# A change to a kernel

A Trainium2 kernel in raw Bass. Each change is traced through the code before it is run; then its result is given, and at the end why.

## The inputs

From the reference program:

~~~python
D_MODEL = 2048
BATCH = 1
SEQ = 256
DEPTH = 1
CHUNK = 64
N_MEM = 256
POOL_WINDOWS = (2, 4, 8, 16)
POOL_GROUPS = len(POOL_WINDOWS)
POOL_WIDTH = D_MODEL
POOL_GROUP_DIM = POOL_WIDTH // POOL_GROUPS
SSD_EXPAND = 2
SSD_INNER = SSD_EXPAND * D_MODEL
SSD_HEAD_DIM = 64
SSD_HEADS = SSD_INNER // SSD_HEAD_DIM
SSD_GROUPS = 8
SSD_STATE = 128
SSD_CONV = 4
SSD_CONV_DIM = SSD_INNER + 2 * SSD_GROUPS * SSD_STATE
N_BRANCH = 2
IN_COLS = POOL_WIDTH + SSD_INNER + SSD_CONV_DIM + SSD_HEADS + N_BRANCH * D_MODEL
X_HEADS = 4
X_HEAD_DIM = 128
X_WIDTH = X_HEADS * X_HEAD_DIM
D_FF = 5632
EPS = 1e-6
kernel_name = "hybrid_pool_ssd_macaron_sandwich_block"
~~~

The reference program's inputs, by name, type and shape:

~~~text
x: float32 [1, 256, 2048]
mem: float32 [1, 256, 2048]
ffn1_pre_g: float32 [1, 2048]
ffn1_w1: float32 [1, 2048, 5632]
ffn1_w3: float32 [1, 2048, 5632]
ffn1_w2: float32 [1, 5632, 2048]
ffn1_post_g: float32 [1, 2048]
mix_pre_g: float32 [1, 2048]
w_in: float32 [1, 2048, 16448]
b_gate: float32 [1, 4096]
pool_w: float32 [1, 4, 512, 512]
pool_scale: float32 [1, 2048]
w_pool_out: float32 [1, 2048, 2048]
conv_w: float32 [1, 4, 6144]
conv_b: float32 [1, 6144]
dt_bias: float32 [1, 64]
a_log: float32 [1, 64]
d_skip: float32 [1, 64]
ssd_norm_g: float32 [1, 4096]
w_ssd_out: float32 [1, 4096, 2048]
w_mix_out: float32 [1, 2048, 2048]
mix_post_g: float32 [1, 2048]
xattn_pre_g: float32 [1, 2048]
mem_norm_g: float32 [1, 2048]
w_q: float32 [1, 2048, 512]
w_k: float32 [1, 2048, 512]
w_v: float32 [1, 2048, 512]
w_xo: float32 [1, 512, 2048]
xattn_post_g: float32 [1, 2048]
ffn2_pre_g: float32 [1, 2048]
ffn2_w1: float32 [1, 2048, 5632]
ffn2_w3: float32 [1, 2048, 5632]
ffn2_w2: float32 [1, 5632, 2048]
ffn2_post_g: float32 [1, 2048]
~~~

## The kernel

This version passes the check below. Parts that the changes do not touch are left out, as marked.

~~~python
from contextlib import ExitStack
import concourse.bass as bass
from concourse import mybir
ALU = mybir.AluOpType
ACT = mybir.ActivationFunctionType
F32 = mybir.dt.float32
F32R = mybir.dt.float32r
BF16 = mybir.dt.bfloat16
AX = mybir.AxisListType
P = 128
RING = 4
AHEAD = 3
CK = 2
NCOL = 512
EPS = 1e-6
# ... lines 16 to 18 left out
X_HEADS = 4
KB = 1024
BASE = 16512
def hybrid_block(nc, x, mem, ffn1_pre_g, ffn1_w1, ffn1_w3, ffn1_w2, ffn1_post_g, mix_pre_g, w_in, b_gate,
# ... lines 23 to 26 left out
    _, S, D = x.shape
    DFF = ffn1_w1.shape[2]
    INNER = w_ssd_out.shape[1]
    CONV = conv_w.shape[2]
    HEADS = dt_bias.shape[1]
    GROUPS = (CONV - INNER) // 2 // P
    HPG = HEADS // GROUPS
    T = S // P
    KD = D // P
    M = NCOL // P
    NJ = D // NCOL
    NP = DFF // NCOL
    CD = KD // CK
# ... lines 40 to 83 left out
    def first(name):
        return jobs[name][1]
    def end(name):
        return jobs[name][1] + jobs[name][2]
    def slot(name):
        return jobs[name][0] % 2
# ... lines 90 to 94 left out
    areas = {0: [], 1: []}
    for q in range(4):
        areas[q % 2].append(("pre0", q))
# ... lines 98 to 103 stand in the diff
    areas[0] += [("merged", j) for j in range(NJ)] + [("mem", q) for q in range(4)]
    for q in range(4):
        areas[q % 2].append(("pre2", q))
# ... lines 107 to 111 left out
    def use(k, name):
        return areas[k].index(name) + 1
# ... lines 114 to 117 left out
    with ExitStack() as ctx:
        def at(name, kb, shape, dt=F32):
            return nc.alloc_sbuf_tensor_at(name, shape, dt, offset=BASE + int(kb * KB))
# ... lines 121 to 123 left out
        res = at("res", 48, [P, T, D])
        uh = at("uh", 64, [P, KD, S], F32R)
        ul = at("ul", 80, [P, KD, S], F32R)
        hidh = at("hidh", 96, [P, DFF // P, S], F32R)
        hidl = at("hidl", 140, [P, DFF // P, S], F32R)
        silu_g = at("silu_g", 184, [P, T, NCOL])
        hid = at("hid", 188, [P, T, NCOL])
        F = at("F", 184, [P, T, D])
# ... lines 132 to 135 left out
        pool_x = at("pool_x", 148, [P, M, S])
        win_a = at("win_a", 152, [P, M, S])
        win_b = at("win_b", 156, [P, M, S])
# ... lines 139 to 144 stand in the diff
        cT = at("cT", 144, [P, M, S])
        E = at("E", 140, [P, HPG, 3 * P])
        csb = at("csb", 152, [P, HPG, T, P])
        xc = at("xc", 160, [P, M, S])
        X = at("X", 164, [P, T, NCOL])
# ... lines 150 to 158 stand in the diff
        dtb_bc = at("dtb_bc", 172, [P, HEADS])
        alog_bc = at("alog_bc", 172.25, [P, HEADS])
        dt_rows = at("dt_rows", 172.5, [HEADS, S])
        ynh = at("ynh", 128, [P, INNER // P, S], F32R)
        ynl = at("ynl", 96, [P, INNER // P, S], F32R)
        sig_b = at("sig_b", 160, [P, T, D])
# ... lines 165 to 169 left out
        V = at("V", 148, [P, T, NCOL])
        qT = at("qT", 152, [P, M, S])
        prob = at("prob", 156, [P, T, X_HEADS, S])
# ... lines 173 to 175 left out
        smax = at("smax", 180, [P, 4, T * X_HEADS])
        row_bc = at("row_bc", 200, [P, 2, NCOL])
        d_bc = at("d_bc", 204, [P, HEADS])
        ident = at("ident", 204.5, [P, P])
        tri = at("tri", 205, [P, P])
# ... lines 181 to 193 stand in the diff
        A = ctx.enter_context(nc.psum_tensor("A", [P, 2, T, NCOL], F32))
        def tok(s):
            return J[:, s]
        def feat(s):
            return J[:, s].rearrange("p t (a n) -> p (t a) n", n=S)
        def area(k):
            return A[:, k].rearrange("p t (a n) -> p (t a) n", n=S)
        cs_dram = nc.dram_tensor("cs_dram", [T, HEADS, P], F32).ap()
        def sem(name):
            return ctx.enter_context(nc.semaphore(name))
# ... lines 204 to 208 left out
        evacuated = [sem("evacuated0"), sem("evacuated1")]
        row_loaded = [sem("row_loaded0"), sem("row_loaded1")]
        t_ready = [sem("t_ready0"), sem("t_ready1")]
        t_high = [sem("t_high0"), sem("t_high1")]
        t_moved = [sem("t_moved0"), sem("t_moved1")]
# ... lines 214 to 220 left out
        res_ready = sem("res_ready")
        res_squares = sem("res_squares")
        var_ready = sem("var_ready")
        root_ready = sem("root_ready")
        normed = sem("normed")
        step = sem("step")
        mix_loaded = sem("mix_loaded")
        pooled_ready = sem("pooled_ready")
# ... lines 229 to 231 left out
        gate_biased = sem("gate_biased")
        gate_ready = sem("gate_ready")
        dt_step = sem("dt_step")
        dt_func = sem("dt_func")
# ... lines 236 to 253 left out
        max_ready = sem("max_ready")
# ... lines 255 to 401 left out
        def _(pe):
# ... lines 403 to 413 left out
            def token_chunks(name, xh, xl, ks, last_k, i=None, per=0, before=None):
                o = tok(slot(name))
                for k in ks:
# ... lines 417 to 419 left out
                    for kk in range(CK):
                        for t in range(T):
# ... lines 422 to 424 left out
                            mm = nc.tensor.matmul(o[:, t], a, wl[:, r, kk], start=False,
                                                  stop=(k == last_k and kk == CK - 1))
                    mm.then_inc(used, 1)
            def feature_chunks(name, xh, xl, ks, last_k, i=None, per=0, before=None):
                o = feat(slot(name))
                for k in ks:
                    if before is not None:
                        before(k)
                    r = take(i, per)
                    for kk in range(CK):
                        a, b = xh[:, k * CK + kk], xl[:, k * CK + kk]
                        for m in range(M):
                            h, l = wh[:, r, kk, m * P:(m + 1) * P], wl[:, r, kk, m * P:(m + 1) * P]
                            nc.tensor.matmul(o[:, m], h, b, start=(k == 0 and kk == 0 and m % 2 == 0), stop=False,
                                             skip_group_check=True)
                            nc.tensor.matmul(o[:, m], h, a, start=False, stop=False, skip_group_check=True)
                            mm = nc.tensor.matmul(o[:, m], l, a, start=False,
                                                  stop=(k == last_k and kk == CK - 1), skip_group_check=True)
                    mm.then_inc(used, 1)
            def claim_area(k, name, i=None, per=1):
                n = use(k, name) - 1
                if n >= 1:
                    pe.wait_ge(t_moved[k], lin(n, i, per))
            def turn(k, src):
                o = area(k)
                for m in range(M):
# ... lines 451 to 467 stand in the diff
                        pe.wait_ge(x_loaded[q], 16)
                    else:
                        pe.wait_ge(res_ready, updates_before(n) + T * (q + 1))
                    claim_area(q % 2, (f"pre{n}", q))
                    turn(q % 2, res[:, :, q * NCOL:(q + 1) * NCOL])
            def pre_wait(n):
                def before(k):
                    if k % 2 == 0:
                        q = k // 2
                        pe.wait_ge(t_moved[q % 2], use(q % 2, (f"pre{n}", q)))
                return before
# ... lines 479 to 484 left out
            def ffn(f):
# ... lines 486 to 489 left out
                def pair(i=None):
# ... lines 491 to 495 left out
                    before = pre_wait(n) if i is None else None
# ... lines 497 to 513 left out
                with pe.Fori(0, NJ // 2) as i:
                    chunk[0] = first(("down", f, 0))
                    for o in range(2):
                        claim(("down", f, o), i)
                        token_chunks(("down", f, o), hidh, hidl, range(CF - 2), CF - 1, i, 2 * CF)
                        pe.wait_ge(t_moved[0], use(0, ("hidden", f, NP - 1)))
# ... lines 520 to 524 left out
            nc.tensor.transpose(J[:, 0, 0, 0:KD], rows[0:KD, 0, :], ident[0:KD, 0:KD]).then_inc(cols_ready, 1)
            turn_res(0, (1,))
# ... lines 527 to 536 stand in the diff
            wdh = wh[:, r].rearrange("p k n -> p (k n)").rearrange("p (k n) -> p k n", n=HEADS)
            wdl = wl[:, r].rearrange("p k n -> p (k n)").rearrange("p (k n) -> p k n", n=HEADS)
            for k in range(KD):
                nc.tensor.matmul(o, wdh[:, k], ul[:, k], start=(k == 0), stop=False)
                nc.tensor.matmul(o, wdh[:, k], uh[:, k], start=False, stop=False)
                mm = nc.tensor.matmul(o, wdl[:, k], uh[:, k], start=False, stop=(k == KD - 1))
            mm.then_inc(used, 1)
# ... lines 544 to 548 left out
            pe.wait_ge(evacuated[slot("dt")], moved("dt"))
# ... lines 550 to 577 left out
            def cb(half, pair):
                pe.wait_ge(bc_silu, 2 * half + 2)
                claim_area(1, ("cb", 2 * half + pair))
                for q in range(2):
                    m = 2 * pair + q
                    nc.tensor.matmul(A[:, 1, q, 0:S], bT[:, m, 0:P], cT[:, m, :], start=True, stop=True)
                    mm = nc.tensor.matmul(A[:, 1, q, S:S + P], bT[:, m, P:S], cT[:, m, P:S], start=True, stop=True)
# ... lines 585 to 596 left out
            def group(i=None):
# ... lines 598 to 621 left out
                for h in range(HPG):
# ... lines 623 to 625 left out
                    mm = nc.tensor.matmul(A[:, 1, 1, c], E[:, h, 2 * P:3 * P], Xdt[:, 1, c], start=False, stop=True)
# ... lines 627 to 648 left out
            for j in range(NJ):
                claim(("mix_out", j))
                if j == 0:
                    pe.wait_ge(t_moved[0], use(0, ("merged", NJ - 2)))
                for k in range(CD):
                    if j == 0 and k == 3:
                        turn_merged(NJ - 1)
                    if j == 0 and k == CD - 2:
                        pe.wait_ge(t_moved[0], use(0, ("merged", NJ - 1)))
                    if (j, k) in ((1, 3), (1, 6), (2, 1), (2, 4)):
                        q = ((1, 3), (1, 6), (2, 1), (2, 4)).index((j, k))
                        pe.wait_ge(mem_normed, T)
                        claim_area(0, ("mem", q))
                        turn(0, memx[:, :, q * NCOL:(q + 1) * NCOL])
                    token_chunks(("mix_out", j), uh, ul, range(k, k + 1), CD - 1)
# ... lines 664 to 674 stand in the diff
            pe.wait_ge(evacuated[slot("k")], moved("k"))
            pe.wait_ge(evacuated[slot("q")], moved("q"))
            for t in range(T):
                claim_area(t, f"score{t}")
                for h in range(X_HEADS):
                    mm = nc.tensor.matmul(area(t)[:, h], qT[:, h, t * P:(t + 1) * P], kT[:, h], start=True, stop=True)
                mm.then_inc(t_ready[t], 1)
            token_chunks("v", memh, meml, range(1, 7), CD - 1)
            pe.wait_ge(probs_scaled, T)
            for mt in range(T):
# ... lines 685 to 688 left out
                tr.then_inc(t_ready[mt], 1)
# ... lines 690 to 694 left out
            for h in range(X_HEADS):
                if h == X_HEADS // 2:
                    pe.wait_ge(evacuated[slot("v")], moved("v"))
                for mt in range(T):
                    mm = nc.tensor.matmul(feat(slot("attend"))[:, h], V[:, mt, h * P:(h + 1) * P], probT[:, mt, h],
# ... lines 700 to 712 left out
        def _(act):
            at_chunk = [0]
            act.dma_start(rows[0:KD, 0, :], ffn1_pre_g[0].rearrange("(b p) -> b p", p=P)).then_inc(first_row_loaded, 16)
            def advance(i=None, per=0):
                c = at_chunk[0] + AHEAD
                at_chunk[0] += 1
                if c < NCH:
                    r = c % RING
                    act.wait_ge(loaded[r], lin(16 * (c // RING + 1), i, 16 * per // RING))
                    if i is not None or c >= RING:
                        act.wait_ge(used, lin(c - RING + 1, i, per))
                    nc.scalar.activation(wh[:, r], raw[:, r], ACT.Copy).then_inc(high, 1)
            def to(n, i=None, per=0):
                assert at_chunk[0] <= n, (at_chunk[0], n)
                while at_chunk[0] < n:
                    advance(i, per)
            def done(i=None, per=0):
                act.wait_ge(used, lin(at_chunk[0], i, per))
# ... lines 731 to 733 left out
            roots = [0]
# ... lines 735 to 739 left out
            def next_root(ap=slice(0, T)):
                roots[0] += 1
                root(roots[0], None, ap)
# ... lines 743 to 747 left out
            def split_area(k, name, gain, dst):
                act.wait_ge(t_ready[k], use(k, name))
# ... lines 750 to 753 left out
            def pre_high(n, q):
                split_area(q % 2, (f"pre{n}", q), G_COL[f"pre{n}"] + q * M, uh[:, q * M:(q + 1) * M])
            def res_square(n, t):
                if n == 0:
                    for q in range(4):
                        act.wait_ge(x_loaded[q], 16)
# ... lines 760 to 776 stand in the diff
                first_splits(1)
                pre_high(n, 1)
                first_splits(2)
                advance()
                pre_high(n, 2)
                advance()
                pre_high(n, 3)
                advance()
                for t in range(T):
                    res_square(n, t)
                next_root()
            def ffn(f):
                def silu(i=None):
                    done(i, 2 * CD)
# ... lines 791 to 799 stand in the diff
                    dst = hidh[:, j * M:(j + 1) * M] if i is None else hidh[:, bass.ds(i * M, M)]
                    nc.scalar.activation(dst, area(0), ACT.Copy).then_inc(t_high[0], 1)
                c0 = first(("gate", f, 0))
# ... lines 803 to 818 left out
                if f == 0:
                    with act.Fori(0, NJ // 2) as i:
                        at_chunk[0] = d0
                        for o in range(2):
                            to(d0 + (o + 1) * CF, i, 2 * CF)
                            done(i, 2 * CF)
                            before = names[number(("down", f, o)) - 1]
                            act.wait_ge(evacuated[slot(before)], i + moved(before))
                            for t in range(T):
                                sq = nc.scalar.activation(A[:, 1, t], tok(slot(("down", f, o)))[:, t], ACT.Square,
                                                          accum_out=ssq_job[:, t, bass.ds(i * 2 + o, 1)])
# ... lines 830 to 837 left out
            fetch_root(0)
            act.wait_ge(cols_ready, 2)
# ... lines 840 to 864 stand in the diff
                    act.wait_ge(used, end(f"pw{g - 1}"))
                nc.scalar.activation(poolh[:], win_a[:], ACT.Copy).then_inc(pooled_high, 1)
            def pool_mixed(g):
                to(end(f"pw{g}"))
                done()
                for m in range(M):
                    c = PS_COL + g * M + m
                    a = nc.scalar.activation(mixh[:, g * M + m], feat(slot(f"pw{g}"))[:, m], ACT.Copy, scale=cols[:, c:c + 1])
# ... lines 873 to 887 stand in the diff
            def conv_silu(name, dst, n, i=None, per=0):
                act.wait_ge(evacuated[slot(name)], lin(moved(name), i, 1))
                nc.scalar.activation(dst, dst, ACT.Silu).then_inc(n, 1)
            pool_mixed(3)
            c0 = first(("gate_a", 0))
            with act.Fori(0, NJ) as j:
                at_chunk[0] = c0
                to(c0 + CD + 1, j, 2 * CD)
                act.wait_ge(gate_biased, j + 1)
                nc.scalar.activation(sig_a[:], sig_a[:], ACT.Sigmoid).then_inc(gate_ready, 1)
# ... lines 898 to 905 left out
            def finish_square(g0, i=None):
                act.wait_ge(gated, lin(g0 + 1, i, 1))
                for t in range(T):
                    sq = nc.scalar.activation(zs[:, t], yb[:, t], ACT.Square, accum_out=ssq_res[:, t:t + 1])
                sq.then_inc(y_squares, 1)
            def finish_z(g0, i=None):
# ... lines 912 to 918 stand in the diff
                    if i is None:
                        dst, sc = yn[:, g0 * M + m], cols[:, NG_COL + g0 * M + m:NG_COL + g0 * M + m + 1]
# ... lines 921 to 924 left out
                a.then_inc(t_moved[0], 1)
# ... lines 926 to 987 left out
            for t in range(T):
                if t >= 1:
                    act.wait_ge(mem_squares, t)
                nc.scalar.activation(mem_junk[:], memx[:, t], ACT.Square, accum_out=ssq_res[:, t:t + 1]).then_inc(mem_squares, 1)
# ... lines 992 to 999 left out
                    to(first(("mix_out", jj)) + k)
                    split_area(0, ("mem", q), G_COL["mem"] + q * M, memh[:, q * M:(q + 1) * M])
# ... lines 1002 to 1013 stand in the diff
            to(end("k"))
            done()
            nc.scalar.activation(kT[:], feat(slot("k")), ACT.Copy).then_inc(evacuated[slot("k")], 1)
            to(end("k") + 2)
            pre_high(2, 2)
            pre_high(2, 3)
            to(end("q"))
# ... lines 1021 to 1032 stand in the diff
            to(first("v") + 7)
            for mt in range(T):
                act.wait_ge(t_ready[mt], use(mt, f"probT{mt}"))
                nc.scalar.activation(probT[:, mt], area(mt), ACT.Copy).then_inc(t_moved[mt], 1)
            to(end("v"))
            done()
            nc.scalar.activation(V[:, :, 0:2 * P], tok(slot("v"))[:, :, 0:2 * P], ACT.Copy).then_inc(v_moved, 1)
            nc.scalar.activation(V[:, :, 2 * P:], tok(slot("v"))[:, :, 2 * P:], ACT.Copy).then_inc(evacuated[slot("v")], 1)
            for b in range(2):
                act.wait_ge(attended, b + 1)
                nc.scalar.activation(oh[:, 2 * b:2 * b + 2], feat(slot("attend"))[:, 2 * b:2 * b + 2], ACT.Copy).then_inc(o_high, 1)
# ... lines 1044 to 1055 left out
        def _(dve):
            at_chunk = [0]
            steps = [0]
            loop = [None, 0]
            def link(ins):
                steps[0] += 1
                ins.then_inc(step, 1)
                dve.wait_ge(step, lin(steps[0], *loop))
            def advance(i=None, per=0):
                c = at_chunk[0] + AHEAD
                at_chunk[0] += 1
                if c < NCH:
                    r = c % RING
                    dve.wait_ge(high, lin(c + 1, i, per))
                    nc.vector.tensor_tensor(wl[:, r], raw[:, r], wh[:, r].bitcast(F32), ALU.subtract).then_inc(low, 1)
            def to(n, i=None, per=0):
                assert at_chunk[0] <= n, (at_chunk[0], n)
                while at_chunk[0] < n:
                    advance(i, per)
            def done(i=None, per=0):
                dve.wait_ge(used, lin(at_chunk[0], i, per))
# ... lines 1077 to 1079 left out
            roots = [0]
            def inv_root(total, n_elem, ap=slice(0, T)):
                roots[0] += 1
                nc.vector.tensor_scalar(sv[:, ap], total, 1.0 / n_elem, EPS, ALU.mult, ALU.add).then_inc(var_ready, 1)
                dve.wait_ge(root_ready, roots[0])
                link(nc.vector.reciprocal(sr[:, ap], ss[:, ap]))
# ... lines 1086 to 1092 left out
            def gain_product(name, i, col):
                row_wait(name, i)
                nc.vector.tensor_tensor(F[:, :, col], tok(slot(name)),
                                        row_bc[:, slot(name)].unsqueeze(1).to_broadcast([P, T, NCOL]),
                                        ALU.mult).then_inc(evacuated[slot(name)], 1)
            def post_var(factor):
                link(nc.vector.tensor_reduce(ssum, ssq_job, AX.X, ALU.add))
                f = factor ** -2
                nc.vector.tensor_scalar(sv, ssum, f / D, f * EPS, ALU.mult, ALU.add).then_inc(var_ready, 1)
            def update(n, t, c):
                nc.vector.scalar_tensor_tensor(out=res[:, t, c], in0=F[:, t, c], scalar=sr[:, t:t + 1], in1=res[:, t, c],
                                               op0=ALU.mult, op1=ALU.add).then_inc(res_ready, 1)
            def post_norm(n, last_name, pause=lambda: None, between=lambda q: None):
                if n != 3:
                    dve.wait_ge(evacuated[slot(last_name)], moved(last_name))
                roots[0] += 1
                dve.wait_ge(root_ready, roots[0])
                link(nc.vector.reciprocal(sr, ss))
# ... lines 1111 to 1128 stand in the diff
                        dve.wait_ge(t_high[k], high_use(k, name) - 1 + m // 2)
                    l = nc.vector.scalar_tensor_tensor(out=dst[:, m], in0=area(k)[:, m], scalar=cols[:, gain + m:gain + m + 1],
                                                       in1=hi[:, m].bitcast(F32), op0=ALU.mult, op1=ALU.subtract)
# ... lines 1132 to 1148 stand in the diff
                        first_splits(q)
                        pre_low(n, q)
                    first_splits(2)
                advance()
                pre_low(n, 2)
                advance()
                pre_low(n, 3)
                if n == 0:
# ... lines 1157 to 1167 stand in the diff
                def hidden_low(i=None, j=0):
                    dve.wait_ge(t_high[0], lin(high_use(0, ("hidden", f, j)), i, 1))
                    sl = slice(j * M, (j + 1) * M) if i is None else bass.ds(i * M, M)
                    nc.vector.tensor_tensor(hidl[:, sl], area(0), hidh[:, sl].bitcast(F32), ALU.subtract).then_inc(t_moved[0], 1)
                def pair(i=None):
# ... lines 1173 to 1175 left out
                    if i is not None:
                        hidden_low(i - 1)
                    to(c0 + 2 * CD, i, 2 * CD)
# ... lines 1179 to 1185 stand in the diff
                with dve.Fori(1, NP) as j:
                    pair(j)
                at_chunk[0] = first(("down", f, 0))
# ... lines 1189 to 1197 left out
                else:
                    for j in range(NJ):
                        to(end(("down", f, j)))
                        gained(("down", f, j), 3 * NJ + j + 1, col=slice(j * NCOL, (j + 1) * NCOL),
                               last=0.5 if j == NJ - 1 else None)
            dve.wait_ge(cols_ready, 1)
# ... lines 1204 to 1214 stand in the diff
                dve.wait_ge(step, steps[0])
                src = pool_x
                for n in range(g + 1):
# ... lines 1218 to 1225 left out
                nc.vector.tensor_tensor(win_a[:], win_b[:], pool_x[:], ALU.subtract).then_inc(pooled_ready, 1)
# ... lines 1227 to 1229 left out
            def pool_mixed(g):
                to(end(f"pw{g}"))
                dve.wait_ge(pw_high, g + 1)
                for m in range(M):
                    c = PS_COL + g * M + m
                    l = nc.vector.scalar_tensor_tensor(out=mixl[:, g * M + m], in0=feat(slot(f"pw{g}"))[:, m],
                                                       scalar=cols[:, c:c + 1], in1=mixh[:, g * M + m].bitcast(F32),
                                                       op0=ALU.mult, op1=ALU.subtract)
                l.then_inc(evacuated[slot(f"pw{g}")], 1)
            def conv(name, dst, blk, i=None, per=0, blk_per=0, pause=True):
# ... lines 1240 to 1245 stand in the diff
                for m in range(M):
                    l = nc.vector.tensor_scalar(dst[:, m], o[:, m], col(TAPS - 1, m), col(None, m), ALU.mult, ALU.add)
                link(l)
                for sh in range(1, TAPS):
# ... lines 1250 to 1252 left out
                    if sh < TAPS - 1:
                        link(l)
                    else:
# ... lines 1256 to 1271 stand in the diff
            dve.wait_ge(dt_func, 3)
            nc.vector.tensor_scalar(ab, ex, 1.0, None, ALU.add).then_inc(dt_step, 1)
            dve.wait_ge(dt_step, 1)
            dve.wait_ge(dt_func, 4)
# ... lines 1276 to 1283 left out
            nc.vector.scalar_tensor_tensor(out=av, in0=dtv, scalar=-1.0, in1=small[:, EA].unsqueeze(1).to_broadcast([P, T, HEADS]),
                                           op0=ALU.mult, op1=ALU.mult).then_inc(a_ready, 1)
# ... lines 1286 to 1311 left out
            with dve.Fori(0, NJ) as j:
                at_chunk[0] = c0
                loop[0] = j
                loop[1] = 0
# ... lines 1316 to 1324 stand in the diff
                done(j, 2 * CD)
                dve.wait_ge(gate_ready, j + 1)
                nc.vector.tensor_tensor(F[:, :, bass.ds(j * NCOL, NCOL)], tok(slot(("pool_out", 0))), sig_a[:],
                                        ALU.mult).then_inc(merged, 1)
                dve.wait_ge(merged, j + 1)
                dve.sem_inc(evacuated[slot(("pool_out", 0))], 1)
# ... lines 1331 to 1334 left out
            def cb_masked(half, pair):
                dve.wait_ge(t_ready[1], use(1, ("cb", 2 * half + pair)))
# ... lines 1337 to 1351 left out
            def finish_gate(g0, i=None):
                dve.wait_ge(t_ready[1], lin(use(1, ("Y", g0)), i, 1))
                nc.vector.tensor_tensor(yb[:], A[:, 1], yb[:], ALU.add).then_inc(t_moved[1], 1)
                dve.wait_ge(t_moved[1], lin(use(1, ("Y", g0)), i, 1))
                dve.wait_ge(evacuated[slot(("z", 0))], lin(moved(("z", g0)), i, 1))
                nc.vector.tensor_tensor(yb[:], yb[:], zs[:], ALU.mult).then_inc(gated, 1)
            def finish_var(g0, i=None):
                dve.wait_ge(y_squares, lin(g0 + 1, i, 1))
                nc.vector.tensor_scalar(sv, ssq_res, 1.0 / WG, EPS, ALU.mult, ALU.add).then_inc(var_ready, 1)
            def finish_scale(g0, i=None):
                dve.wait_ge(root_ready, lin(g_root + g0 + 1, i, 1))
                link(nc.vector.reciprocal(sr, ss))
                for t in range(T):
# ... lines 1365 to 1377 stand in the diff
                    dve.wait_ge(t_moved[1], use(1, ("cb", 1)))
                    conv("C1", cT, INNER // P + GROUPS + M)
                else:
# ... lines 1381 to 1406 left out
                nc.vector.tensor_tensor(E[:], E[:], c.to_broadcast([P, HPG, 3 * P]), ALU.mult).then_inc(w_ready, 1)
                to(c0 + CD + 6, i, per)
                dve.wait_ge(t_moved[0], lin(use(0, ("xT", 0)), i, 2))
                dt_sl = slice(0, HPG) if i is None else bass.ds(i * HPG, HPG)
                nc.vector.tensor_tensor(heads(Xdt[:]), heads(X[:]), small[:, DTV:DTV + T, dt_sl].unsqueeze(3).to_broadcast([P, T, HPG, HEAD_DIM]),
                                        ALU.mult).then_inc(xdt_ready, 1)
                link(nc.vector.tensor_tensor(heads(yb[:]), heads(X[:]),
# ... lines 1414 to 1424 stand in the diff
            at_chunk[0] = c0
            to(c0 + 1)
            finish_gate(GROUPS - 1)
# ... lines 1428 to 1434 left out
                                        ynh[:, b * M:(b + 1) * M].bitcast(F32), ALU.subtract).then_inc(yn_low, 1)
            for j in range(NJ):
                name = ("gate_b", j)
# ... lines 1438 to 1445 stand in the diff
                    for b in range(3 * j, min(3 * j + 3, GROUPS)):
                        to(end(name) + 2 + b - 3 * j)
                        yn_split(b)
            def merged_low(j):
                dve.wait_ge(t_high[0], high_use(0, ("merged", j)))
                nc.vector.tensor_tensor(ul[:, j * M:(j + 1) * M], area(0), uh[:, j * M:(j + 1) * M].bitcast(F32),
                                        ALU.subtract).then_inc(t_moved[0], 1)
            for j in range(NJ):
# ... lines 1454 to 1462 left out
                nc.vector.tensor_tensor(sg, tok(slot(name)), sg, ALU.mult).then_inc(evacuated[slot(name)], 1)
                dve.wait_ge(evacuated[slot(name)], moved(name))
                nc.vector.tensor_tensor(Fj, Fj, sg, ALU.add).then_inc(merged, 1)
# ... lines 1466 to 1470 left out
            for t in range(T):
                nc.vector.tensor_scalar(memx[:, t], memx[:, t], sr[:, t:t + 1], None, ALU.mult).then_inc(mem_normed, 1)
            for j in range(NJ):
                to(end(("mix_out", j)))
                gained(("mix_out", j), NJ + j + 1, col=slice(j * NCOL, (j + 1) * NCOL), last=1.0 if j == NJ - 1 else None)
                for jj, k, q in {0: ((1, 3, 0), (1, 6, 1)), 1: ((2, 1, 2), (2, 4, 3))}.get(j, ()):
# ... lines 1477 to 1483 stand in the diff
            to(end("k") + 2)
# ... lines 1485 to 1496 stand in the diff
                n = slice(t * X_HEADS, (t + 1) * X_HEADS)
                dve.wait_ge(probs, t + 1)
                dve.sem_inc(t_moved[t], 1)
                link(nc.vector.reciprocal(smax[:, 3, n], smax[:, 2, n]))
                nc.vector.tensor_tensor(prob[:, t], prob[:, t], smax[:, 3, n].unsqueeze(2).to_broadcast([P, X_HEADS, S]),
                                        ALU.mult).then_inc(probs_scaled, 1)
            to(end("v"))
            for b in range(2):
# ... lines 1505 to 1507 left out
                o.then_inc((o_low, evacuated[slot("attend")])[b], 1)
# ... lines 1509 to 1546 left out
~~~

## The check

Each version is built for the chip and then run in the instruction-level simulator with its race detector on. The run must end, and the outputs must be finite and agree with the reference within bounds. A version can fail by a data race, a semaphore race, a deadlock, NaN or inf, wrong values, a read of memory that it has not written, or a refusal by the build. The simulator fills memory that was never written with NaN and refuses most reads of bytes that still belong to an earlier tile. The race detector takes semaphore waits and drains, with what follows from them, as order. Queue order serves between TensorE's matmuls and transposes, except in the row-tile case below; on another engine it does not order a compute instruction's write after an earlier compute instruction's read, whatever the distance. It also counts as data races, when nothing orders them, two engines on one PSUM bank and 32-partition quadrant, reads included; two matmuls from different row tiles of one tiling mode into one bank and quadrant; and two Pool instructions in which different Q7 cores both read or both write the same 16 partitions, the cores being counted from each operand's start partition. A wait on an engine's compute instruction covers its earlier compute instructions. Most reads of SBUF or PSUM bytes last written under another tensor's name are refused, padding included.

## Change 1, to the kernel above

~~~diff
--- before.py
+++ after.py
@@ -98,6 +98,7 @@
     areas[0] += [("hidden", 0, j) for j in range(NP)]
     for q in range(4):
         areas[q % 2].append(("pre1", q))
+    areas[0] += ["rbc"]
     areas[1] += ["dt", "cs", "csT", ("cb", 0), ("cb", 1), ("cb", 2), ("cb", 3)] + [("Y", g) for g in range(GROUPS)]
     for g in range(GROUPS):
         areas[0] += [("xT", g), ("yT", g)]
@@ -139,6 +140,7 @@
         sig_a = at("sig_a", 160, [P, T, NCOL])
         invc = at("invc", 164, [P, 4, S])
         diag = at("diag", 156, [P, T, P])
+        ones = at("ones", 157, [P, P])
         yn = at("yn", 96, [P, INNER // P, S])
         cbm = at("cbm", 128, [P, GROUPS, 3 * P])
         bT = at("bT", 140, [P, M, S])
@@ -150,9 +152,11 @@
         Xdt = at("Xdt", 168, [P, T, NCOL])
         zs = at("zs", 172, [P, T, NCOL])
         yb = at("yb", 176, [P, T, NCOL])
-        small = at("small", 180, [P, 16, HEADS])
-        DTR, AB, EX, LG, DTV, AV, CS, REM = 0, 2, 4, 6, 8, 10, 12, 14
-        EA = 15
+        rbc = at("rbc", 180, [P, S])
+        small = at("small", 181, [P, 8, HEADS])
+        DTV, AV, CS, REM, EA = 0, 2, 4, 6, 7
+        dtw = at("dtw", 184, [P, 8, HEADS])
+        DTR, AB, EX, LG = 0, 2, 4, 6
         cst = at("cst", 168, [P, P])
         upper = at("upper", 169, [P, P])
         rows = at("rows", 168, [P, 4, P])
@@ -181,13 +185,12 @@
         cols = at("cols", 205.5, [P, 368])
         stat = at("stat", 206.9375, [P, 32])
         ssq_job = stat[:, 0:8].rearrange("p (t j) -> p t j", t=T)
-        ssum, sv, ss, sr, ssq_res, sr_ffn = (stat[:, 8 + 2 * i:10 + 2 * i] for i in range(6))
-        ssq_half = stat[:, 20:24].rearrange("p (t h) -> p t h", t=T)
-        UPDATES = {1: 2 * T, 2: 2 * T, 3: NJ * T, 4: 2 * T}
+        ssum, sv, ss, sr, ssq_res, sr_u, sr_q = (stat[:, 8 + 2 * i:10 + 2 * i] for i in range(7))
+        UPDATES = {1: NJ * T, 2: NJ * T, 3: NJ * T, 4: 2 * T}
         def updates_before(n):
             return sum(UPDATES[b] for b in UPDATES if b < n)
         def squares_before(n):
-            return (0, T, 3 * T, 5 * T)[n]
+            return n * T
         G_COL = {"pre0": 0, "pre1": KD, "pre2": 2 * KD, "pre3": 3 * KD, "mem": 4 * KD}
         PS_COL, NG_COL, CW_COL, CB_COL = 5 * KD, 6 * KD, 8 * KD, 8 * KD + 192
         J = ctx.enter_context(nc.psum_tensor("J", [P, 2, T, NCOL], F32))
@@ -451,17 +454,6 @@
                     for t in range(T):
                         tr = nc.tensor.transpose(o[:, m, t * P:(t + 1) * P], src[:, t, m * P:(m + 1) * P], ident[:])
                 tr.then_inc(t_ready[k], 1)
-            def turn_pre(n, qs):
-                for q in qs:
-                    claim_area(q % 2, (f"pre{n}", q))
-                    for t in range(T):
-                        pe.wait_ge(normed, 1 + T * (n - 1) + t + 1)
-                        for m in range(M):
-                            c = slice(q * NCOL + m * P, q * NCOL + (m + 1) * P)
-                            mm = nc.tensor.matmul(area(q % 2)[:, m, t * P:(t + 1) * P], res[:, t, c], diag[:, t],
-                                                  start=True, stop=True, skip_group_check=True)
-                        if t == T - 1:
-                            mm.then_inc(t_ready[q % 2], 1)
             def turn_res(n, qs):
                 for q in qs:
                     if n == 0:
@@ -527,10 +519,14 @@
             pe.wait_ge(cols_ready, 2)
             ffn(0)
             claim("pin0")
-            turn_pre(1, (0, 1))
+            turn_res(1, (0, 1))
             feature_chunks("pin0", uh, ul, range(0, 2), CD - 1, before=pre_wait(1))
-            turn_pre(1, (2, 3))
-            feature_chunks("pin0", uh, ul, range(2, CD), CD - 1, before=pre_wait(1))
+            turn_res(1, (2, 3))
+            feature_chunks("pin0", uh, ul, range(2, 7), CD - 1, before=pre_wait(1))
+            pe.wait_ge(normed, 2)
+            claim_area(0, "rbc")
+            nc.tensor.matmul(A[:, 0, 0, 0:S], ones[:], diag[:].rearrange("p t n -> p (t n)"), start=True, stop=True).then_inc(t_ready[0], 1)
+            feature_chunks("pin0", uh, ul, range(7, CD), CD - 1, before=pre_wait(1))
             claim("dt")
             r = take()
             o = J[0:HEADS, slot("dt"), 0, 0:S]
@@ -664,11 +660,11 @@
             pe.wait_ge(t_moved[0], use(0, ("mem", 3)))
             claim("k")
             feature_chunks("k", memh, meml, range(0, 7), CD - 1)
-            turn_pre(2, (0, 1))
+            turn_res(2, (0, 1))
             feature_chunks("k", memh, meml, range(7, CD), CD - 1)
             claim("q")
             feature_chunks("q", uh, ul, range(0, 2), CD - 1, before=pre_wait(2))
-            turn_pre(2, (2, 3))
+            turn_res(2, (2, 3))
             feature_chunks("q", uh, ul, range(2, CD), CD - 1, before=pre_wait(2))
             claim("v")
             token_chunks("v", memh, meml, range(0, 1), CD - 1)
@@ -760,17 +756,6 @@
                 else:
                     act.wait_ge(res_ready, updates_before(n + 1))
                 nc.scalar.activation(F[:, t], res[:, t], ACT.Square, accum_out=ssq_res[:, t:t + 1]).then_inc(res_squares, 1)
-            def half_square(n, t, h):
-                act.wait_ge(res_ready, updates_before(n) + 2 * t + h + 1)
-                c = slice(h * D // 2, (h + 1) * D // 2)
-                nc.scalar.activation(F[:, t, c], res[:, t, c], ACT.Square, accum_out=ssq_half[:, t, h:h + 1]).then_inc(res_squares, 1)
-            def pre_norm(n):
-                for t in range(T):
-                    for h in range(2):
-                        half_square(n, t, h)
-                    next_root(slice(t, t + 1))
-                for q in range(4):
-                    pre_high(n, q)
             def pre_norm_behind(n, first_splits=lambda r: None):
                 first_splits(0)
                 pre_high(n, 0)
@@ -791,9 +776,9 @@
                     if i is not None:
                         act.wait_ge(evacuated[slot(("up", f, 0))], lin(moved(("up", f, 0)), i - 1, 1))
                     if i is None:
-                        act.wait_ge(normed, {0: 1, 1: 2 * T + 2}[f])
+                        act.wait_ge(normed, {0: 1, 1: 4}[f])
                     for t in range(T):
-                        a = nc.scalar.activation(silu_g[:, t], tok(slot(("gate", f, 0)))[:, t], ACT.Silu, scale=sr_ffn[:, t:t + 1])
+                        a = nc.scalar.activation(silu_g[:, t], tok(slot(("gate", f, 0)))[:, t], ACT.Silu, scale=sr_u[:, t:t + 1])
                     a.then_inc(evacuated[slot(("gate", f, 0))], 1)
                 def hidden_high(i=None, j=0):
                     act.wait_ge(t_ready[0], lin(use(0, ("hidden", f, j)), i, 1))
@@ -840,25 +825,17 @@
             pre_norm_behind(0, first_split)
             ffn(0)
             next_root()
-            pre_norm(1)
-            to(end("pin0"))
-            done()
-            nc.scalar.activation(pool_x[:], feat(slot("pin0")), ACT.Copy).then_inc(evacuated[slot("pin0")], 1)
+            pre_norm_behind(1)
             to(end("dt") + 2)
             act.wait_ge(mix_loaded, 64)
             nc.scalar.activation(small[:, EA], alog_bc[:], ACT.Exp).then_inc(dt_func, 1)
             act.wait_ge(t_moved[1], use(1, "dt"))
-            nc.scalar.activation(small[:, EX:EX + T], small[:, DTR:DTR + T], ACT.Abs).then_inc(dt_func, 1)
+            nc.scalar.activation(dtw[:, EX:EX + T], dtw[:, DTR:DTR + T], ACT.Abs).then_inc(dt_func, 1)
             act.wait_ge(dt_func, 2)
-            nc.scalar.activation(small[:, EX:EX + T], small[:, EX:EX + T], ACT.Exp, scale=-1.0).then_inc(dt_func, 1)
+            nc.scalar.activation(dtw[:, EX:EX + T], dtw[:, EX:EX + T], ACT.Exp, scale=-1.0).then_inc(dt_func, 1)
             to(end("dt") + 3)
             act.wait_ge(dt_step, 1)
-            nc.scalar.activation(small[:, LG:LG + T], small[:, AB:AB + T], ACT.Ln).then_inc(dt_func, 1)
-            def pool_in(g):
-                to(end(f"pin{g}"))
-                done()
-                act.wait_ge(pooled_ready, g)
-                nc.scalar.activation(pool_x[:], feat(slot(f"pin{g}")), ACT.Copy).then_inc(evacuated[slot(f"pin{g}")], 1)
+            nc.scalar.activation(dtw[:, LG:LG + T], dtw[:, AB:AB + T], ACT.Ln).then_inc(dt_func, 1)
             def pool_high(g):
                 act.wait_ge(pooled_ready, g + 1)
                 if g >= 1:
@@ -873,15 +850,12 @@
                 a.then_inc(pw_high, 1)
             to(end("dt") + 3)
             pool_high(0)
-            pool_in(1)
             pool_mixed(0)
             to(end("pw0") + 3)
             pool_high(1)
-            pool_in(2)
             pool_mixed(1)
             to(end("pw1") + 3)
             pool_high(2)
-            pool_in(3)
             pool_mixed(2)
             to(end("pw2") + 3)
             pool_high(3)
@@ -912,7 +886,9 @@
                 act.wait_ge(used, lin(end(("z", g0)), i, 2 * CD))
                 if i is not None or g0 >= 1:
                     act.wait_ge(root_ready, lin(g_root + g0, i, 1))
-                nc.scalar.activation(zs[:], tok(slot(("z", 0))), ACT.Silu).then_inc(evacuated[slot(("z", 0))], 1)
+                for t in range(T):
+                    a = nc.scalar.activation(zs[:, t], tok(slot(("z", 0)))[:, t], ACT.Silu, scale=sr_u[:, t:t + 1])
+                a.then_inc(evacuated[slot(("z", 0))], 1)
             def finish_y(g0, i=None):
                 act.wait_ge(t_ready[0], lin(use(0, ("yT", g0)), i, 2))
                 for m in range(M):
@@ -1002,12 +978,9 @@
             next_root()
             advance()
             for t in range(T):
-                for h in range(2):
-                    advance()
-                    half_square(2, t, h)
-            for t in range(T):
-                next_root(slice(t, t + 1))
                 advance()
+                res_square(2, t)
+            next_root()
             to(first("k") + 7)
             pre_high(2, 0)
             pre_high(2, 1)
@@ -1021,12 +994,11 @@
             done()
             nc.scalar.activation(qT[:], feat(slot("q")), ACT.Copy).then_inc(evacuated[slot("q")], 1)
             to(first("v") + 2)
-            scale = float(P) ** -0.5
             for t in range(T):
                 act.wait_ge(max_ready, t + 1)
                 for h in range(X_HEADS):
                     n = t * X_HEADS + h
-                    e = nc.scalar.activation(prob[:, t, h], area(t)[:, h], ACT.Exp, bias=smax[:, 1, n:n + 1], scale=scale,
+                    e = nc.scalar.activation(prob[:, t, h], area(t)[:, h], ACT.Exp, bias=smax[:, 1, n:n + 1], scale=sr_q[:, t:t + 1],
                                              accum_out=smax[:, 2, n:n + 1])
                 e.then_inc(probs, 1)
                 advance()
@@ -1111,18 +1083,19 @@
                 pause()
                 if UPDATES[n] == NJ * T:
                     for q in range(NJ):
-                        if q == NJ - 1:
+                        if n == 3 and q == NJ - 1:
                             gain_product(last_name, None, slice(q * NCOL, (q + 1) * NCOL))
                             dve.wait_ge(evacuated[slot(last_name)], moved(last_name))
                         for t in range(T):
                             update(n, t, slice(q * NCOL, (q + 1) * NCOL))
+                        if q == 1:
+                            pause()
                         if q >= NJ - 2:
                             between(q - (NJ - 2))
                 else:
                     for t in range(T):
                         for q in range(2):
                             update(n, t, slice(q * D // 2, (q + 1) * D // 2))
-                            pause()
             def low_area(k, name, gain, hi, dst):
                 for m in range(M):
                     if m % 2 == 0:
@@ -1132,17 +1105,11 @@
                 l.then_inc(t_moved[k], 1)
             def pre_low(n, q):
                 low_area(q % 2, (f"pre{n}", q), G_COL[f"pre{n}"] + q * M, uh[:, q * M:(q + 1) * M], ul[:, q * M:(q + 1) * M])
-            def pre_scale(n, pause=lambda: None):
-                for t in range(T):
-                    dve.wait_ge(res_squares, squares_before(n) + 2 * (t + 1))
-                    link(nc.vector.tensor_tensor(ssq_res[:, t:t + 1], ssq_half[:, t, 0:1], ssq_half[:, t, 1:2], ALU.add))
-                    inv_root(ssq_res[:, t:t + 1], D, ap=slice(t, t + 1))
-                    nc.vector.tensor_scalar(diag[:, t], ident[:], sr[:, t:t + 1], None, ALU.mult).then_inc(normed, 1)
-                    pause()
-            def pre_norm(n):
-                pre_scale(n)
-                for q in range(4):
-                    pre_low(n, q)
+            def pre_root(n):
+                dve.wait_ge(res_squares, squares_before(n) + T)
+                roots[0] += 1
+                nc.vector.tensor_scalar(sv, ssq_res, 1.0 / D, EPS, ALU.mult, ALU.add).then_inc(var_ready, 1)
+                dve.wait_ge(root_ready, roots[0])
             def pre_norm_behind(n, first_splits=lambda r: None):
                 if n == 0:
                     for q in range(2):
@@ -1157,11 +1124,14 @@
                     dve.wait_ge(cols_ready, 3)
                     nc.vector.tensor_copy(cols[:, KD:], J[:, 1, 0, KD:368]).then_inc(cols_ready, 1)
                 advance()
-                dve.wait_ge(res_squares, squares_before(n) + T)
-                roots[0] += 1
-                nc.vector.tensor_scalar(sv, ssq_res, 1.0 / D, EPS, ALU.mult, ALU.add).then_inc(var_ready, 1)
-                dve.wait_ge(root_ready, roots[0])
-                nc.vector.reciprocal(sr_ffn, ss).then_inc(normed, 1)
+                pre_root(n)
+                if n != 1:
+                    nc.vector.reciprocal(sr_u, ss).then_inc(normed, 1)
+                else:
+                    link(nc.vector.reciprocal(sr_u, ss))
+                    for t in range(T):
+                        d = nc.vector.tensor_scalar(diag[:, t], ident[:], sr_u[:, t:t + 1], None, ALU.mult)
+                    d.then_inc(normed, 1)
             def ffn(f):
                 c0 = first(("gate", f, 0))
                 g, u = ("gate", f, 0), ("up", f, 0)
@@ -1179,7 +1149,7 @@
                     done(i, 2 * CD)
                     dve.wait_ge(evacuated[slot(g)], lin(moved(g), i, 1))
                     for t in range(T):
-                        h = nc.vector.scalar_tensor_tensor(out=hid[:, t], in0=tok(slot(u))[:, t], scalar=sr_ffn[:, t:t + 1],
+                        h = nc.vector.scalar_tensor_tensor(out=hid[:, t], in0=tok(slot(u))[:, t], scalar=sr_u[:, t:t + 1],
                                                            in1=silu_g[:, t], op0=ALU.mult, op1=ALU.mult)
                     h.then_inc(evacuated[slot(u)], 1)
                 pair()
@@ -1204,11 +1174,15 @@
             nc.vector.tensor_copy(cols[:, 0:KD], J[:, 0, 0, 0:KD]).then_inc(cols_ready, 1)
             pre_norm_behind(0, first_split)
             ffn(0)
+            nc.vector.memset(ones[:], 1.0)
             dve.wait_ge(job_squares, NJ)
             post_var(0.5)
-            post_norm(1, ("down", 0, NJ - 1))
-            pre_norm(1)
+            post_norm(1, ("down", 0, NJ - 1), between=lambda q: pre_low(1, q))
+            pre_norm_behind(1)
             def pool_window(g):
+                done()
+                nc.vector.tensor_tensor(pool_x[:], feat(slot(f"pin{g}")), rbc[:].unsqueeze(1).to_broadcast([P, M, S]),
+                                        ALU.mult).then_inc(evacuated[slot(f"pin{g}")], 1)
                 dve.wait_ge(evacuated[slot(f"pin{g}")], moved(f"pin{g}"))
                 if g >= 1:
                     dve.wait_ge(pooled_high, g)
@@ -1240,6 +1214,7 @@
                 done(i, per)
                 nb = CONV // P
                 o = feat(slot(name))
+                link(nc.vector.tensor_tensor(o, o, rbc[:].unsqueeze(1).to_broadcast([P, M, S]), ALU.mult))
                 def col(tap, m):
                     c = CW_COL + tap * nb + blk + m if tap is not None else CB_COL + blk + m
                     return cols[:, c:c + 1] if i is None else cols[:, bass.ds(i * blk_per + c, 1)]
@@ -1256,16 +1231,21 @@
                         l.then_inc(evacuated[slot(name)], 1)
                     if pause:
                         advance(i, per)
+            to(first("pin0") + 5)
+            dve.wait_ge(t_ready[0], use(0, "rbc"))
+            nc.vector.tensor_copy(rbc[:], A[:, 0, 0, 0:S]).then_inc(t_moved[0], 1)
             to(end("pin0"))
+            dve.wait_ge(t_moved[0], use(0, "rbc"))
             dve.wait_ge(mix_loaded, 64)
             pool_window(0)
             to(end("dt"))
             done()
-            nc.vector.tensor_copy(dt_rows[:], J[0:HEADS, slot("dt"), 0, 0:S]).then_inc(evacuated[slot("dt")], 1)
+            nc.vector.tensor_tensor(dt_rows[:], J[0:HEADS, slot("dt"), 0, 0:S], rbc[0:HEADS], ALU.mult).then_inc(evacuated[slot("dt")], 1)
             to(end("dt") + 2)
             dve.wait_ge(mix_loaded, 64)
             dve.wait_ge(t_ready[1], use(1, "dt"))
-            dtr, ab, ex, lg, dtv, av = (small[:, n:n + T] for n in (DTR, AB, EX, LG, DTV, AV))
+            dtr, ab, ex, lg = (dtw[:, n:n + T] for n in (DTR, AB, EX, LG))
+            dtv, av = (small[:, n:n + T] for n in (DTV, AV))
             nc.vector.tensor_tensor(dtr, A[:, 1, 0, 0:T * HEADS].rearrange("p (t h) -> p t h", t=T),
                                     dtb_bc[:].unsqueeze(1).to_broadcast([P, T, HEADS]), ALU.add).then_inc(t_moved[1], 1)
             to(end("dt") + 3)
@@ -1316,9 +1296,10 @@
                 to(c0 + CD, j, 2 * CD)
                 done(j, 2 * CD)
                 row_wait(("gate_a", 0), j)
-                nc.vector.tensor_tensor(sig_a[:], tok(slot(("gate_a", 0))),
-                                        row_bc[:, slot(("gate_a", 0))].unsqueeze(1).to_broadcast([P, T, NCOL]),
-                                        ALU.add).then_inc(gate_biased, 1)
+                for t in range(T):
+                    b = nc.vector.scalar_tensor_tensor(out=sig_a[:, t], in0=tok(slot(("gate_a", 0)))[:, t], scalar=sr_u[:, t:t + 1],
+                                                       in1=row_bc[:, slot(("gate_a", 0))], op0=ALU.mult, op1=ALU.add)
+                b.then_inc(gate_biased, 1)
                 dve.wait_ge(gate_biased, j + 1)
                 dve.sem_inc(evacuated[slot(("gate_a", 0))], 1)
                 to(c0 + 2 * CD, j, 2 * CD)
@@ -1365,13 +1346,14 @@
                     l = nc.vector.tensor_scalar(yb[:, t], yb[:, t], sr[:, t:t + 1], None, ALU.mult)
                 l.then_inc(y_normed, 1)
             g_root = roots[0]
-            GROUP_STEPS = 5
+            GROUP_STEPS = 6
+            FIRST_STEPS = 3
             step0 = steps[0]
             def group(i=None):
                 c0 = first(("x", 0))
                 at_chunk[0] = c0
                 per = 2 * CD
-                steps[0] = step0 if i is None else step0 + 2
+                steps[0] = step0 if i is None else step0 + FIRST_STEPS
                 loop[0], loop[1] = i, GROUP_STEPS
                 if i is None:
                     dve.wait_ge(used, c0)
@@ -1414,11 +1396,11 @@
                                              d_bc[:, dt_sl].unsqueeze(1).unsqueeze(3).to_broadcast([P, T, HPG, HEAD_DIM]), ALU.mult))
                 to(c0 + 2 * CD, i, per)
             group()
-            assert steps[0] == step0 + GROUP_STEPS + 2, steps[0] - step0
+            assert steps[0] == step0 + GROUP_STEPS + FIRST_STEPS, steps[0] - step0
             with dve.Fori(1, GROUPS) as g:
                 group(g)
-            assert steps[0] == step0 + 2 + GROUP_STEPS
-            steps[0] = step0 + 2 + GROUP_STEPS * GROUPS
+            assert steps[0] == step0 + FIRST_STEPS + GROUP_STEPS
+            steps[0] = step0 + FIRST_STEPS + GROUP_STEPS * GROUPS
             loop[0] = None
             roots[0] = g_root + GROUPS
             c0 = first(("gate_b", 0))
@@ -1438,8 +1420,10 @@
                 to(end(name))
                 done()
                 row_wait(name)
-                nc.vector.tensor_tensor(sig_b[:, :, j * NCOL:(j + 1) * NCOL], tok(slot(name)),
-                                        row_bc[:, slot(name)].unsqueeze(1).to_broadcast([P, T, NCOL]), ALU.add).then_inc(gate_biased, 1)
+                for t in range(T):
+                    b = nc.vector.scalar_tensor_tensor(out=sig_b[:, t, j * NCOL:(j + 1) * NCOL], in0=tok(slot(name))[:, t],
+                                                       scalar=sr_u[:, t:t + 1], in1=row_bc[:, slot(name)], op0=ALU.mult, op1=ALU.add)
+                b.then_inc(gate_biased, 1)
                 dve.wait_ge(gate_biased, NJ + j + 1)
                 dve.sem_inc(evacuated[slot(name)], 1)
                 if j < NJ - 1:
@@ -1477,7 +1461,9 @@
                     to(first(("mix_out", jj)) + k)
                     low_area(0, ("mem", q), G_COL["mem"] + q * M, memh[:, q * M:(q + 1) * M], meml[:, q * M:(q + 1) * M])
             post_norm(2, ("mix_out", NJ - 1), pause=advance)
-            pre_scale(2, advance)
+            pre_root(2)
+            link(nc.vector.reciprocal(sr_u, ss))
+            nc.vector.tensor_scalar(sr_q, sr_u, float(P) ** -0.5, None, ALU.mult).then_inc(normed, 1)
             to(first("k") + 7)
             pre_low(2, 0)
             pre_low(2, 1)
@@ -1485,12 +1471,12 @@
             pre_low(2, 2)
             pre_low(2, 3)
             to(first("v") + 1)
-            scale = float(P) ** -0.5
+            dve.wait_ge(normed, 3)
             for t in range(T):
                 n = slice(t * X_HEADS, (t + 1) * X_HEADS)
                 dve.wait_ge(t_ready[t], use(t, f"score{t}"))
                 link(nc.vector.tensor_reduce(smax[:, 0, n], area(t), AX.X, ALU.max))
-                nc.vector.tensor_scalar(smax[:, 1, n], smax[:, 0, n], -scale, None, ALU.mult).then_inc(max_ready, 1)
+                nc.vector.tensor_scalar(smax[:, 1, n], smax[:, 0, n], sr_q[:, t:t + 1], -1.0, ALU.mult, ALU.mult).then_inc(max_ready, 1)
             for t in range(T):
                 advance()
                 advance()
~~~

### Trace

**1. The diff in order.**
- `areas[0]` gains "rbc" after pre1.
- New `ones` at 157 KiB, `rbc` at 180, `small` at 181 with 8 rows, `dtw` at 184.
- `stat` gets `sr_u` and `sr_q`; `UPDATES` and `squares_before` change.
- PE: `turn_pre` becomes `turn_res` for n=1,2, and one matmul into `A[:, 0, 0, 0:S]` is added.
- ACT: half squares and `pool_in` go. The z Silu and the Exp get a scale; dt work moves to `dtw`.
- DVE: updates run q-major, `pre_root` is added, `rbc` is copied, `pool_window` evacuates, conv scales PSUM in place, gates use `sr_u`, step constants change, and `sr_q` is written.

**2. Space and names.**
- `rbc` is 256*4 = 1 KiB, 180..181. `small` is 8*64*4 = 2 KiB, 181..183. Both lie inside the old `small` (180..184).
- `EA=7` is the row after REM 6, as 15 was the row after 14. EA is read for `av`; the REM write is unprinted.
- `dtw` is 184..186, inside `F` (184..200). ACT writes F under `res_square(1)`. DVE writes `dtr` only after `pre_root` waited for res_squares 2+2 = 4.
- Every `dtw` row is written before its read: DTR, then EX, AB, LG. F columns 0..511 are rewritten by the gate_a loop, after the `dt_func, 4` wait covers ACT's reads. The DVE reads of LG stand in unprinted lines, before the `av` product.

**3. `ones` and `diag`.** `ones` is 157..157.5, over `hidl` (140..184) and under `win_b` (156..160). Is the memset ordered after PE's reads of `hidl`? It follows `ffn(0)` on DVE, whose down evacuations need `used`; those lines are unprinted, but a PSUM read of the last down requires that count. PE reads `ones` after `pe.wait_ge(normed, 2)`, which covers earlier DVE work. `win_b` is rewritten only after DVE waited t_ready[0] for rbc.

**4. Counters.**
- `normed`: n=0 gives 1, n=1 gives 2, n=2 gives 3, n=3 gives 4. Waits are 1, 2, 3 and 4 (`{0: 1, 1: 4}`).
- `res_squares`: thresholds 2, 4, 6, 8 against T per n.
- `res_ready`: 8 each for 1, 2, 3. `turn_res(1, q)` waits 2(q+1), and updates run q outer, t inner, so 2 means both t of q=0.
- Roots: n=1 takes one for post_norm and one for pre_root on DVE; ACT calls `next_root` twice. n=2 matches too.

**5. Start of pin0, base f.** Could the engines block each other? DVE updates q=0,1,2, then `between(0)` is `pre_low(1,0)`. PE has `res_ready` 2 and transposes q=0; ACT does `pre_high(1,0)`; DVE continues. q=3 and `pre_low(1,1)` go likewise. PE runs chunks f, f+1 (already split), then turns q=2,3 with claims on pre1,0 and pre1,1. ACT's three advances wait used f, f+1, f+2; the third needs only the second chunk finished. DVE's follow `high`. Chunks through f+5 are then split. DVE publishes sv, ACT roots, DVE writes `diag` and normed=2, then `to(f+5)` waits used f+4 at most and splits f+6, f+7. PE runs through f+6, issues rbc, then f+7. No cycle.

**6. Area hazards.** ACT put junk squares into `A[:, 1]` during down. The removed normed wait used to cover PE's area 1 write; now the res_ready wait does, since DVE waited `job_squares, NJ` before the updates. For rbc, `claim_area(0, "rbc")` waits for pre1,2's move. The copy increments t_moved[0], keeping `use` aligned for xT. `high_use` is unprinted; rbc makes no t_high increment.

**7. The rbc value.** Output [m, t*128+n] = sum over p of ones[p,m]*diag[p,t,n] = sr_u[n,t]. All rows hold the token scale, in one bank of fp32, with start=True.

**8. `pool_x` reuse on DVE.** The old writer, ACT, waited `pooled_ready, g`. The new write precedes `dve.wait_ge(pooled_high, g)`. Is the earlier read by `win_b - pool_x` ordered? Queue order will not serve. For g=1, ACT stops at end(dt)+3, having split chunks only through end(dt)+5, and then `pool_high(0)` waits pooled_ready 1. pin1 occupies end(dt)..end(dt)+7. DVE's advances to end(pin1) wait `high` for later chunks, which ACT makes after that wait. For g=2,3 the same holds, because `pool_high(g-1)` stands at end(pw{g-2})+3 and the pin has 8 chunks. The order is real though indirect. The calls for g>=1 are unprinted; `done()` waits for whatever `at_chunk` they set. RAW is closed by the wait on `evacuated`.

**9. Conv.** `tensor_tensor(o, o, rbc...)` has one PSUM and one SBUF input and a 4-byte fp32 output, legal on VectorE by the Trainium skill's PSUM page. `done` precedes it and `link` orders the taps. Scaling before the shifts is right, because each source token carries its own scale. Steps: conv now 4; first group 4+4+1 = 9 = 6+3. Loop group: 4 + yb 1 + reciprocal 1 = 6. At i=1 the base is step0+3+6 = step0+9. Total 9+7*6 = 51 = 3+6*8. The asserts hold.

**10. dt, z, gates.** `rbc[0:HEADS]` is [64,256], matching `dt_rows`. z and both gates are token-major, so `sr_u[:, t:t+1]` is the right axis, and the bias is added after scaling. `sr_u` is next rewritten for n=2, after z's evacuation and `gate_biased` were waited for. `sr` stays separate for y and mem.

**11. Cross-attention, base K = first("k").** DVE advances K and K+1 in post_norm, then `pre_root(2)` needs res_squares 6. ACT's advances K, K+1, K+2 need used up to K+2; PE can run K..K+2 from splits already made. Squares need res_ready 24, which DVE gives. No cycle; both then run to K+7, PE finishes seven chunks and turns q=0,1. Scores use raw q: bias = -max*sr_q and scale = sr_q, sr_q = sr_u/sqrt(128), which equals softmax of the normalised scores. The `sr_q` read is preceded by `normed, 3`, and ACT's by max_ready. n=3 rewrites `sr_u` after that wait.

**12. Weighing.** No fault follows from the printed lines. The riskiest new access is the DVE write of `pool_x` for g>=1, closed by `dve.wait_ge(high, lin(c + 1, i, per))` behind ACT's `act.wait_ge(pooled_ready, g + 1)`. The unprinted `pool_window` calls and `high_use` leave some doubt. The forecast is a pass.

Verdict before the run: it passes the check (chance of passing: 80 in 100).

### Result

The version passed the check.

## Why change 1 passed

A near version deadlocked:

~~~text
DeadlockException: Deadlock detected!
simulate(): machine quiescent with 46 timeline(s) still parked — deadlock:
  core 0 I-10851: parked on SemWait { wait: SyncWait { sync_type: semaphore, id: 102, ant_name: Some("loaded2"), wait_mode: sem_ge_imm, wait_value: Some(1104), wait_reg: None }, receive_overhead_ns: 4 }
  core 0 I-13004: parked on SemWait { wait: SyncWait { sync_type: semaphore, id: 112, ant_name: Some("t_ready0"), wait_mode: sem_ge_imm, wait_value: Some(16), wait_reg: None }, receive_overhead_ns: 7 }
[cut]
~~~

From that version to this one:

~~~diff
--- before.py
+++ after.py
@@ -1089,5 +1089,6 @@
                         for t in range(T):
                             update(n, t, slice(q * NCOL, (q + 1) * NCOL))
-                        pause()
+                        if q == 1:
+                            pause()
                         if q >= NJ - 2:
                             between(q - (NJ - 2))
@@ -1231,4 +1232,5 @@
                     if pause:
                         advance(i, per)
+            to(first("pin0") + 5)
             dve.wait_ge(t_ready[0], use(0, "rbc"))
             nc.vector.tensor_copy(rbc[:], A[:, 0, 0, 0:S]).then_inc(t_moved[0], 1)
~~~

The easiest place to break was DVE's wait for `rbc`. Let f be `first("pin0")`. After `pre_norm_behind(1)` DVE has advanced three times and split the low parts through chunk f+5. PE issues `rbc` only after `range(2, 7)`, so it needs the low part of f+6 first. `to(first("pin0") + 5)` makes DVE split f+6 and f+7 before `dve.wait_ge(t_ready[0], use(0, "rbc"))`.

The near version lacks that line. Its message shows `t_ready0` waited to 16. In `areas[0]`, 2 pre0 entries, 11 hidden and 2 pre1 put `rbc` at use 16. The other wait is `loaded2` at 1104 = 16 × 69, which is chunk 274. With 176 gate/up and 88 down chunks, f is 264, so this is f+10. It reuses the slot of f+6, likely not refilled because DVE had not split it. The refill lines are not printed.

The other differing line limits `post_norm(2, ...)` to two advances, one before the loop and one after q=1. ACT prints two advances before `res_square(2, 0)` waits for `res_ready` 16, the value of `updates_before(3)`. A pause after every q would likely park DVE at a third advance with 12 updates made (not run: that version stopped earlier). These rules come from the code's waits, not from a skill page.

On a chip. No chip run of this version is shown, and a pass in the simulator leaves that open.

The trace in hindsight. Step 5 decided it: it follows DVE through `to(f+5)`, which splits f+6 and f+7, and PE through f+6 before `rbc`. The near version's message confirms that this order is the critical one. Step 11 counts the two `post_norm` advances correctly, but does not say that ACT gives exactly two before its `res_ready` wait. Step 8 rested on unprinted `pool_window` calls and on an assumed chunk order after `dt`. Step 6 relied on `high_use`, whose body is not printed, and step 3 used unprinted down evacuations. The pass settles these doubts for the simulator only. One number in step 11 is false: the squares of n=2 wait for `updates_before(3)`, which is 8 + 8 = 16, not 24. DVE has made 16 updates by the end of `post_norm(2, ...)`, so the conclusion of that step stands.

To carry over. When an engine that also feeds a weight ring gains a wait on a matmul placed in mid-job, count the chunks that the matmul's queue must consume first, and check that the waiting engine has already split each of them.
